# A change to a kernel

A Trainium2 kernel in raw Bass. Each change is traced through the code before it is run; then its result is given, and at the end why.

## The inputs

From the reference program:

~~~python
D_MODEL = 1024
BATCH = 1
SEQ = 256
DEPTH = 2
D_MIX = D_MODEL
SSM_WIDTH = D_MIX // 2
SSM_CH = 16
SSM_GROUPS = SSM_WIDTH // SSM_CH
SSM_STATE = 64
GM_WIDTH = D_MIX - SSM_WIDTH
GM_HEADS = 4
GM_HEAD_DIM = GM_WIDTH // GM_HEADS
GM_CHUNK = 128
D_FF = ((8 * D_MODEL // 3 + 127) // 128) * 128
IN_COLS = SSM_WIDTH + 2 * GM_WIDTH
EPS = 1e-6
DT_MIN = 1e-3
DT_MAX = 1e-1
kernel_name = "hybrid_s5_gmlp_macaron"
_drawn_inputs = setup_inputs
def setup_inputs(seed: int = 0) -> dict:
    key = jax.random.key(seed)
    ks = jax.random.split(key, 26)
    f32 = jnp.float32
    nrm = lambda k, shape, scale: scale * jax.random.normal(k, shape, f32)
    gain = lambda k, shape: 1.0 + 0.05 * jax.random.normal(k, shape, f32)
    n_idx = jnp.arange(SSM_STATE, dtype=f32)
    return {
        "x": jax.random.normal(ks[0], (BATCH, SEQ, D_MODEL), f32),
        "norm_ffn1": gain(ks[1], (DEPTH, D_MODEL)),
        "ffn1_w_in": nrm(ks[2], (DEPTH, D_MODEL, 2 * D_FF), D_MODEL ** -0.5),
        "ffn1_w_out": nrm(ks[3], (DEPTH, D_FF, D_MODEL), D_FF ** -0.5),
        "norm_mix": gain(ks[4], (DEPTH, D_MODEL)),
        "mix_w_in": nrm(ks[5], (DEPTH, D_MODEL, IN_COLS), D_MODEL ** -0.5),
        "ssm_a_re": -0.5 + nrm(ks[6], (DEPTH, SSM_GROUPS, SSM_STATE), 0.01),
        "ssm_a_im": math.pi * n_idx + nrm(ks[7], (DEPTH, SSM_GROUPS, SSM_STATE), 0.01),
        "ssm_log_dt": jax.random.uniform(ks[8], (DEPTH, SSM_GROUPS), f32,
                                         math.log(DT_MIN), math.log(DT_MAX)),
        "ssm_b_re": nrm(ks[9], (DEPTH, SSM_GROUPS, SSM_STATE, SSM_CH), (2 * SSM_CH) ** -0.5),
        "ssm_b_im": nrm(ks[10], (DEPTH, SSM_GROUPS, SSM_STATE, SSM_CH), (2 * SSM_CH) ** -0.5),
        "ssm_c_re": nrm(ks[11], (DEPTH, SSM_GROUPS, SSM_CH, SSM_STATE), (2 * SSM_STATE) ** -0.5),
        "ssm_c_im": nrm(ks[12], (DEPTH, SSM_GROUPS, SSM_CH, SSM_STATE), (2 * SSM_STATE) ** -0.5),
        "ssm_d": nrm(ks[13], (DEPTH, SSM_GROUPS, SSM_CH), 1.0),
        "ssm_glu_w": nrm(ks[14], (DEPTH, SSM_GROUPS, SSM_CH, 2 * SSM_CH), SSM_CH ** -0.5),
        "ssm_glu_b": nrm(ks[15], (DEPTH, SSM_GROUPS, 2 * SSM_CH), 0.02),
        "gm_v_gain": gain(ks[16], (DEPTH, GM_WIDTH)),
        "gm_w_s": nrm(ks[17], (DEPTH, GM_HEADS, GM_CHUNK, GM_CHUNK), 0.5 * GM_CHUNK ** -0.5),
        "gm_b_s": 1.0 + nrm(ks[18], (DEPTH, GM_HEADS, GM_CHUNK), 0.1),
        "gain_ssm_out": gain(ks[19], (DEPTH, SSM_WIDTH)),
        "gain_gm_out": gain(ks[20], (DEPTH, GM_WIDTH)),
        "mix_w_out": nrm(ks[21], (DEPTH, D_MIX, D_MODEL), D_MIX ** -0.5),
        "norm_ffn2": gain(ks[22], (DEPTH, D_MODEL)),
        "ffn2_w_in": nrm(ks[23], (DEPTH, D_MODEL, 2 * D_FF), D_MODEL ** -0.5),
        "ffn2_w_out": nrm(ks[24], (DEPTH, D_FF, D_MODEL), D_FF ** -0.5),
        "norm_final": gain(ks[25], (D_MODEL,)),
    }
def setup_inputs(seed=0):
    import zlib
    import numpy as np
    out = dict(_drawn_inputs(seed))
    spreads = {}
    factors = {'ssm_a_re': 200.0,
     'ssm_glu_b': 2.83,
     'gm_v_gain': 5.142,
     'norm_ffn2': 2.919,
     'ssm_a_im': 26.688,
     'ssm_log_dt': 26.976,
     'ssm_b_re': 35.792,
     'ssm_b_im': 36.144,
     'ssm_c_re': 36.472,
     'ssm_c_im': 36.96}
    for name, (base, spread) in spreads.items():
        noise = np.random.default_rng([zlib.crc32(name.encode()), seed]).standard_normal(out[name].shape)
        drawn = base * np.exp(spread * noise) if base else spread * noise
        out[name] = __import__('jax').numpy.asarray(drawn.astype(out[name].dtype))
    for name, factor in factors.items():
        out[name] = (out[name] * factor).astype(out[name].dtype)
    return out
~~~

## The kernel

This version passes the check below. Parts that the changes do not touch are left out, as marked.

~~~python
import math
from contextlib import ExitStack
import numpy as np
import concourse.bass as bass
from concourse import mybir
F32 = mybir.dt.float32
F32R = mybir.dt.float32r
I32 = mybir.dt.int32
ALU = mybir.AluOpType
ACT = mybir.ActivationFunctionType
AXX = mybir.AxisListType.X
DEPTH, L, D, P = 2, 256, 1024, 128
FF = 2816
KT = D // P
FT = FF // P
UB = FF // 256
G, CH, ST = 32, 16, 64
NQ = G // 2
T = 4
NC = L // T
HEADS = 4
EPS = 1e-6
RAW, RING = 3, 4
UP1, DN1 = 0, 4 * UB
IN, OUT = DN1 + FT, DN1 + FT + 12
UP2 = OUT + KT
DN2 = UP2 + 4 * UB
HALVES = DN2 + FT
UPS, DNS = (UP1, UP2), (DN1, DN2)
GAIN_OUT = 3 * KT * DEPTH
GAINS = GAIN_OUT + 2 * 4 * DEPTH
# ... lines 32 to 38 stand in the diff
    return l * HALVES + h
def residuals(l, a):
    return 4 * (4 * l + a)
def sums(l, a):
    return 3 * (4 * l + a)
def norm_no(l, i):
    return 3 * l + i
def banks_of_stages():
    roles, out = (0, 1, 2, 3), {}
    for l in range(DEPTH):
# ... lines 49 to 52 left out
    out[DEPTH, "end"] = roles
    return out
ROLES = banks_of_stages()
def build(nc, a, out):
    stack = ExitStack()
    with stack:
        def sb(name, shape, dt=F32):
            return stack.enter_context(nc.sbuf_tensor(name, shape, dt))
        def sem(name):
            return stack.enter_context(nc.semaphore(name))
        with ExitStack() as first_use:
            h_hi = first_use.enter_context(nc.sbuf_tensor("h_hi", [P, FT, L], F32R))
            h_lo = first_use.enter_context(nc.sbuf_tensor("h_lo", [P, FT, L], F32R))
# ... lines 66 to 73 left out
        with ExitStack() as first_use:
            bp = first_use.enter_context(nc.sbuf_tensor("bp", [P, 4, 2, 4, T, CH], F32))
# ... lines 76 to 83 left out
        x_hi = sb("x_hi", [P, KT, L], F32R)
        x_lo = sb("x_lo", [P, KT, L], F32R)
        sil = sb("sil", [P, 2, 2, 256])
        hid = sb("hid", [P, 2, 2, 256])
        junk = [sil[:, t].rearrange("p h m -> p (h m)") for t in range(2)]
# ... lines 89 to 95 stand in the diff
        decay = sb("decay", [P, NQ, NC])
        gw_c = sb("gw_c", [32, NQ, 2, 32])
        ws_raw = sb("ws_raw", [P, HEADS, P])
# ... lines 99 to 101 left out
        ident = sb("ident", [P, P])
        neg_half = sb("neg_half", [P, 1])
        neg_one = sb("neg_one", [P, 1])
        gain_rows = ws_p[0:GAINS, 0, :]
        gains = sb("gains", [P, GAINS])
        ssq = sb("ssq", [P, 4])
        ms_c = sb("ms_c", [P, 2])
        rstd_c = sb("rstd_c", [P, 2])
        w1 = sb("w1", [P, 2, 4, T, 2, CH])
# ... lines 111 to 128 left out
        oms = sb("oms", [P, 4])
        ors = sb("ors", [P, 4])
# ... lines 131 to 137 stand in the diff
        acc_done, x_done = sem("acc_done"), sem("x_done")
        xT_done, xhi_done, xlo_done = sem("xT_done"), sem("xhi_done"), sem("xlo_done")
        sq_done, ms_done, rstd_done = sem("sq_done"), sem("ms_done"), sem("rstd_done")
        sil_done, hid_done, hT_done = sem("sil_done"), sem("hid_done"), sem("hT_done")
        hhi_done, hlo_done = sem("hhi_done"), sem("hlo_done")
        const_done, gain_t, gain_done = sem("const_done"), sem("gain_t"), sem("gain_done")
        pool_chain = sem("pool_chain")
        small_done, w1_done, prep_mm, prep_ev = sem("small_done"), sem("w1_done"), sem("prep_mm"), sem("prep_ev")
        msb_done, ktw_done, tables_done, gw_done = sem("msb_done"), sem("ktw_done"), sem("tables_done"), sem("gw_done")
        ku_done = sem("ku_done")
        zs_done, u_done, e_done = sem("zs_done"), sem("u_done"), sem("e_done")
        rot_done, turn_done, scan_done, un_done = sem("rot_done"), sem("turn_done"), sem("scan_done"), sem("un_done")
        re_done, im_done = sem("re_done"), sem("im_done")
        v_done, vsq_done, vgm_done = sem("v_done"), sem("vsq_done"), sem("vgm_done")
        vss_done, vms_done, vrs_done, vn_done = sem("vss_done"), sem("vms_done"), sem("vrs_done"), sem("vn_done")
        ug_done, s_done, gm_done = sem("ug_done"), sem("s_done"), sem("gm_done")
        y_done, yg_done, z_done, zb_done, tanh_done, o_done, yt_done = (
# ... lines 155 to 161 stand in the diff
            return ap.unsqueeze(2).broadcast_to([ap.shape[0], ap.shape[1], n])
        def gain_of(l, i, k):
            g = (i * DEPTH + l) * KT + k
            return gains[:, g:g + 1]
        def gain_out_of(l, kind, i):
            g = GAIN_OUT + (kind * DEPTH + l) * 4 + i
            return gains[:, g:g + 1]
        def turned(pair, k):
            return bank[2 * pair + k // 2][:, (k % 2) * L:(k % 2) * L + L]
        def stage_of(i):
            return ("ffn1", "mix", "ffn2")[i]
        def came_from(l, i):
            return (l - 1, ACC_FFN2) if i == 0 else (l, (None, ACC_FFN1, ACC_SSM)[i])
        block = stack.enter_context(nc.Block())
        @block.sync
        def _(sp):
            def room(l, c):
                n = l * HALVES // 2 + c
                if n >= RAW:
                    sp.wait_ge(lo_done, 2 * (n - RAW) + 2)
                return n % RAW
            def load_up(l, j, w_in, b, kk):
                s = room(l, UPS[j] // 2 + 2 * b + kk)
                src = w_in[l].rearrange("(t p) m -> p t m", p=P)
                dst = raw[:, s, :].rearrange("p (t g m) -> p t g m", t=4, g=2)
                for g in range(2):
# ... lines 188 to 198 stand in the diff
                sp.dma_start(raw[:, s, :].rearrange("p (t m) -> p t m", t=2), src).then_inc(raw_full[s], 32)
            def load_in(l, j, kk):
                s = room(l, IN // 2 + 2 * j + kk)
                col = (0, 1024, 512)[j]
                src = a["mix_w_in"][l, kk * 512:kk * 512 + 512, col:col + 512].rearrange("(t p) m -> p t m", p=P)
                sp.dma_start(raw[:, s, :].rearrange("p (t m) -> p t m", t=4), src).then_inc(raw_full[s], 32)
            def load_ffn(l, j):
                w_in, w_out = (a["ffn1_w_in"], a["ffn2_w_in"])[j], (a["ffn1_w_out"], a["ffn2_w_out"])[j]
                p = 2 * l + j
                for b in range(UB):
                    for kk in range(2):
                        if p or b or kk:
                            load_up(l, j, w_in, b, kk)
# ... lines 212 to 216 left out
                    if p == 1 and b == 2:
                        sp.wait_ge(half_done, half(0, UP2))
# ... lines 219 to 221 left out
                if p == 2 * DEPTH - 1:
                    sp.wait_ge(half_done, half(l, UP2))
                    sp.dma_start(gfin, a["norm_final"].unsqueeze(0).broadcast_to([P, D])).then_inc(gfin_full, 16)
                for k in range(0, FT, 2):
                    load_rows(l, (DNS[j] + k) // 2, w_out, k)
            def small(dst, src, full=small_full):
                sp.dma_start(dst, src).then_inc(full, 16)
# ... lines 229 to 236 left out
            def load_c(l):
                for i, name in enumerate(("ssm_c_re", "ssm_c_im")):
# ... lines 239 to 242 left out
            def load_late(l):
                sp.wait_ge(const_done, 2)
                for i, name in enumerate(("ssm_b_re", "ssm_b_im")):
# ... lines 246 to 248 left out
                for g2 in range(2):
                    for f in range(2):
# ... lines 251 to 259 stand in the diff
                for j in range(3):
                    for kk in range(2):
                        load_in(l, j, kk)
                for k in range(0, KT, 2):
                    load_rows(l, (OUT + k) // 2, a["mix_w_out"], (k + 4) % KT)
# ... lines 265 to 275 stand in the diff
            def three(o, hi_a, lo_a, hi_b, lo_b, first, last):
                mm(o, hi_a, hi_b, start=first, stop=False)
                mm(o, hi_a, lo_b, start=False, stop=False)
                return mm(o, lo_a, hi_b, start=False, stop=last)
# ... lines 280 to 286 stand in the diff
                    k = 4 * c + j
                    ins = nc.tensor.transpose(turned(pair, j)[:, h * P:h * P + P], x[:, h, k * P:k * P + P], ident[:, :])
                    if h and j % 2:
                        ins.then_inc(xT_done, 1)
            def wide_half(l, i, h, hh, first_block, pair):
                s = half(l, h) % RING
                pe.wait_ge(lo_done, half(l, h) + 1)
                for k2 in range(2):
                    kt = 2 * hh + k2
                    if first_block:
                        pe.wait_ge(xlo_done, 8 * norm_no(l, i) + kt + 1)
                    w = slice(k2 * 512, k2 * 512 + 512)
                    for t in range(2):
# ... lines 300 to 308 stand in the diff
                pair = ROLES[l, stage_of(2 * j)][b % 2]
                if b > 1:
                    pe.wait_ge(hid_done, 2 * UB * f + 2 * (b - 2) + 2)
                for hh in range(4):
                    wide_half(l, 2 * j, UPS[j] + 4 * b + hh, hh, b == 0, pair)
                    if hh == 1 and b:
                        hidden_turn(l, j, b - 1)
            def hidden_turn(l, j, b):
                f = 2 * l + j
                t0 = ROLES[l, stage_of(2 * j)][2]
                pe.wait_ge(hid_done, 2 * UB * f + 2 * b + 2)
                if b > 1:
                    pe.wait_ge(hlo_done, UB * f + b - 1)
                for ft in range(2):
                    for h in range(2):
                        c = ft * L + h * P
                        ins = nc.tensor.transpose(bank[2 * t0 + b % 2][:, c:c + P],
                                                  hid[:, b % 2, h, ft * P:ft * P + P], ident[:, :])
                ins.then_inc(hT_done, 1)
            def rows_half(s, a_hi, a_lo, pairs, first, last):
                for c in range(2):
                    for h in range(2):
                        tok = slice(h * P, h * P + P)
                        w = slice(c * 512, c * 512 + 512)
                        ins = three(bank[2 * pairs[c] + h][:, :], a_hi[:, tok], a_lo[:, tok],
                                    w_hi[:, s, w], w_lo[:, s, w], first, last)
                return ins
            def last_rows(l, h, a_of, pairs, c, t, final):
                tok, w = slice(t * P, t * P + P), slice(c * 512, c * 512 + 512)
                for q in range(2):
                    s = half(l, h + q) % RING
                    a_hi, a_lo = a_of(q)
                    ins = three(bank[2 * pairs[c] + t][:, :], a_hi[:, tok], a_lo[:, tok],
# ... lines 342 to 361 left out
            def prep_small(p, o):
# ... lines 363 to 365 left out
                nc.tensor.transpose(o[:, 96:100], bs_p[:, :], ident[0:4, 0:4]).then_inc(prep_mm, 1)
            def prep_c(p, o):
                pe.wait_ge(c_full, p * 128 + 128)
                for i in range(2):
                    for q8 in range(2):
                        ins = nc.tensor.transpose(o[:, (2 * i + q8) * P:(2 * i + q8 + 1) * P],
                                                  c_raw[:, i, q8, :], ident[:, :])
                ins.then_inc(prep_mm, 1)
            def prep_ws(p, o):
                pe.wait_ge(prep_ev, p * PREP + 1)
                pe.wait_ge(small_done, p * 2 + 2)
                for i in range(HEADS):
                    ins = nc.tensor.transpose(o[:, i * P:(i + 1) * P], ws_p[:, i, :], ident[:, :])
                ins.then_inc(prep_mm, 1)
            def prep_group(p, n, o_w, o_m):
                pe.wait_ge(prep_ev, p * PREP + 3 + n)
                pe.wait_ge(w1_done, p * 4 + n + 1)
                for k in range(2):
                    for q in range(4):
                        nc.tensor.transpose(o_w[k][:, q * P:(q + 1) * P],
                                            w1[:, k, q].rearrange("p s g c -> p (s g c)"), ident[:, :])
                for q in range(4):
                    for r in range(2):
                        ins = mm(o_m[:, q * 32:(q + 1) * 32],
                                 w1[:, r, q].rearrange("p s g c -> p (s g c)"),
                                 cw[:, r, n * 4 + q, 0, :, :].rearrange("p g c -> p (g c)"),
                                 start=r == 0, stop=r == 1)
                ins.then_inc(prep_mm, 1)
            def ffn(l, j):
                f = 2 * l + j
                c0, c1, t0, t1_ = ROLES[l, stage_of(2 * j)]
                for b in range(UB):
                    up_block(l, j, b)
# ... lines 399 to 404 stand in the diff
                            prep_ws(f, bank[2 * t1_])
                pairs = (t1_, c1)
                if f < DEPTH:
                    pe.wait_ge(prep_ev, f * PREP + 3)
                pe.wait_ge(hid_done, 2 * UB * f + 2 * (UB - 2) + 2)
                for k in range(FT - 2):
                    h = DNS[j] + k
                    pe.wait_ge(hlo_done, UB * f + k // 2 + 1)
                    pe.wait_ge(lo_done, half(l, h) + 1)
# ... lines 414 to 421 stand in the diff
                if f < DEPTH:
                    pe.wait_ge(prep_ev, f * PREP + PREP)
                pe.wait_ge(hlo_done, UB * f + UB)
                nxt = (l, 1) if j == 0 else (l + 1, 0) if l + 1 < DEPTH else None
                stage_end(l, DNS[j] + FT - 2, lambda q: (h_hi[:, FT - 2 + q, :], h_lo[:, FT - 2 + q, :]), pairs, nxt)
            def in_block(l, b, part):
                c0, c1, t0, t1_ = ROLES[l, "mix"]
                for hh in part:
                    wide_half(l, 1, IN + 4 * b + hh, hh, b == 0, (c0, c1, c0)[b])
            def mix(l):
                c0, c1, t0, t1_ = ROLES[l, "mix"]
                e = [[bank[2 * t + hf] for hf in range(2)] for t in (t0, t1_)]
# ... lines 434 to 447 left out
                y = (bank[2 * t0], bank[2 * t0 + 1])
# ... lines 449 to 465 left out
                for hf in range(2):
# ... lines 467 to 469 left out
                    pe.wait_ge(im_done, l * 2 + hf + 1)
# ... lines 471 to 483 left out
                z = ((bank[2 * c0], bank[2 * c0 + 1]), (bank[2 * c1], bank[2 * c1 + 1]))
# ... lines 485 to 491 left out
                def out_rows(k, tile, n, pairs, first, last):
# ... lines 493 to 495 left out
                    return rows_half(half(l, h) % RING, x_hi[:, tile, :], x_lo[:, tile, :], pairs, first, last)
                pe.wait_ge(ylo_done, l * 8 + 4)
                for k in range(3):
                    out_rows(k, 4 + k, k + 1, (t0, t1_), k == 0, False).then_inc(half_done, 1)
# ... lines 500 to 505 left out
                for c in range(2):
                    for t in range(2):
                        tok, w = slice(t * P, t * P + P), slice(c * 512, c * 512 + 512)
                        ins = three(bank[2 * (t0, t1_)[c] + t][:, :], x_hi[:, 7, tok], x_lo[:, 7, tok],
                                    w_hi[:, s, w], w_lo[:, s, w], False, True)
                        ins.then_inc(half_done if c and t else acc_done, 1)
                pe.wait_ge(ylo_done, l * 8 + 8)
                for k in range(2):
# ... lines 514 to 524 stand in the diff
                mix(l)
                ffn(l, 1)
        @block.scalar
        def _(act):
            A = nc.scalar.activation
            def split(l, h):
                if h >= HALVES:
                    l, h = l + 1, h - HALVES
                if l == DEPTH:
                    return
                n = half(l, h)
                s = (n // 2) % RAW
                if n == 0:
                    act.wait_ge(first_full, 32)
                elif n % 2 == 0 or n == 1:
                    act.wait_ge(raw_full[s], (n // 2 // RAW + 1) * 32)
                if n >= RING:
                    act.wait_ge(half_done, n - RING + 1)
                A(w_hi[:, n % RING, :], raw[:, s, (n % 2) * 1024:(n % 2) * 1024 + 1024], ACT.Copy).then_inc(hi_done, 1)
            def x_split(l, i, c):
                pair = ROLES[l, stage_of(i)][2 + c]
                for j in range(4):
                    k = 4 * c + j
                    act.wait_ge(xT_done, 4 * norm_no(l, i) + k // 2 + 1)
# ... lines 549 to 555 stand in the diff
                    act.wait_ge(sq_done, 4 * norm_no(l, i) + (2 * t if l == DEPTH else t) + 1)
                A(junk[t], x[:, t, c * 512:c * 512 + 512], ACT.Square, scale=1.0 / math.sqrt(D),
                  accum_out=ssq[:, 2 * c + t:2 * c + t + 1]).then_inc(sq_done, 1)
            def norm_in(l, i, h):
                x_split(l, i, 0)
                if l + i == 0:
                    split(0, 1)
                for t in range(2):
                    squares(l, i, 0, t)
                split(l, h + 2)
                x_split(l, i, 1)
                split(l, h + 3)
                for t in range(2):
                    squares(l, i, 1, t)
            def gate(l, j, b):
# ... lines 571 to 573 left out
                if b == 0:
                    act.wait_ge(rstd_done, norm_no(l, 2 * j) + 1)
                if b > 1:
                    act.wait_ge(hid_done, 2 * UB * f + 2 * (b - 2) + 2)
                for t in range(2):
                    A(sil[:, b % 2, t, :], bank[2 * pair + t][:, 0:256], ACT.Silu,
                      scale=rstd_c[:, t:t + 1]).then_inc(sil_done, 1)
            def hidden_hi(l, j, b):
                t0 = ROLES[l, stage_of(2 * j)][2]
                act.wait_ge(hT_done, UB * (2 * l + j) + b + 1)
                A(h_hi[:, 2 * b:2 * b + 2, :].rearrange("p k c -> p (k c)"), bank[2 * t0 + b % 2][:, :],
                  ACT.Copy).then_inc(hhi_done, 1)
            def prep_small(p, o):
                act.wait_ge(prep_mm, p * PREP + 1)
                A(sv[:, :], o[:, 0:100], ACT.Copy).then_inc(prep_ev, 1)
            def prep_c(p, o):
                act.wait_ge(prep_mm, p * PREP + 2)
                A(cd[:, 0, 0].rearrange("p q c -> p (q c)"), o[:, 0:256], ACT.Copy)
                A(cd[:, 0, 1].rearrange("p q c -> p (q c)"), o[:, 256:512], ACT.Copy, scale=-1.0).then_inc(prep_ev, 1)
            def prep_ws(p, o):
                act.wait_ge(prep_mm, p * PREP + 3)
                A(ws_t[:].rearrange("p i (j n) -> p i j n", j=T),
                  o.rearrange("p (i n j) -> p i j n", i=HEADS, j=T), ACT.Copy).then_inc(prep_ev, 1)
            def prep_group(p, n, o_w, o_m):
                q = slice(n * 4, n * 4 + 4)
                act.wait_ge(prep_mm, p * PREP + 4 + n)
                for k in range(2):
                    A(eb[:, q, k, :], o_w[k].rearrange("p (q m) -> p q m", q=4), ACT.Copy)
                A(m_sb[:, q, :], o_m[:, 0:P].rearrange("p (q m) -> p q m", q=4), ACT.Copy).then_inc(prep_ev, 1)
            def ffn(l, j):
                f = 2 * l + j
                c0, c1, t0, t1_ = ROLES[l, stage_of(2 * j)]
                norm_in(l, 2 * j, UPS[j])
                for h in range(4, 4 * UB + FT + 2):
                    if h % 4 == 3 and 7 <= h < 7 + 4 * UB:
                        gate(l, j, (h - 7) // 4)
                    split(l, UPS[j] + h)
                    if h % 4 == 1 and 9 <= h < 9 + 4 * UB:
                        hidden_hi(l, j, (h - 9) // 4)
# ... lines 613 to 624 stand in the diff
                norm_in(l, 1, IN)
                for h in range(4, 7):
                    split(l, IN + h)
                act.wait_ge(rstd_done, norm_no(l, 1) + 1)
                act.wait_ge(half_done, half(l, IN + 3) + 1)
                for t in range(2):
                    A(zs(t), bank[2 * c0 + t][:, :], ACT.Copy, scale=rstd_c[:, t:t + 1]).then_inc(zs_done, 1)
                split(l, IN + 7)
                split(l, IN + 8)
                act.wait_ge(msb_done, l + 1)
                for j in range(T):
                    for s in range(j + 1):
                        r = 32 * (T - 1 - (j - s))
                        A(kt_w[32 * s:32 * s + 32, :, j, :], m_sb[r:r + 32, :, :], ACT.Copy).then_inc(ktw_done, 1)
                split(l, IN + 9)
                split(l, IN + 10)
                act.wait_ge(half_done, half(l, IN + 7) + 1)
                for t in range(2):
                    A(vg[:, t, :], bank[2 * c1 + t][:, :], ACT.Gelu_apprx_tanh, scale=rstd_c[:, t:t + 1]).then_inc(v_done, 1)
                act.wait_ge(v_done, l * 2 + 2)
                A(vn[:, :, :], vg[:, :, :], ACT.Square).then_inc(vsq_done, 1)
                split(l, IN + 11)
                split(l, OUT)
                act.wait_ge(vss_done, l + 1)
                act.wait_ge(vgm_done, l * 2 + 2)
                act.wait_ge(vrs_done, l + 1)
                for t in range(2):
                    for i in range(HEADS):
                        w = slice(i * P, i * P + P)
                        A(vn[:, t, w], vg[:, t, w], ACT.Copy,
                          scale=vrs[:, t * HEADS + i:t * HEADS + i + 1]).then_inc(vn_done, 1)
                split(l, OUT + 1)
                split(l, OUT + 2)
                act.wait_ge(half_done, half(l, IN + 11) + 1)
                for t in range(2):
                    A(ug[:, t, :], bank[2 * c0 + t][:, :], ACT.Gelu_apprx_tanh, scale=rstd_c[:, t:t + 1]).then_inc(ug_done, 1)
                split(l, OUT + 3)
                def row_sums(y, n):
                    for t in range(2):
                        if n:
                            act.wait_ge(oss_done, l * 4 + t + 1)
                        A(junk[t], y[:, t, :], ACT.Square, accum_out=oss[:, 2 * n + t:2 * n + t + 1]).then_inc(oss_done, 1)
                def y_split(pair, kind, slots):
                    for i in range(4):
                        act.wait_ge(yT_done, l * 4 + 2 * kind + i // 2 + 1)
                        A(x_hi[:, slots[i], :], turned(pair, i), ACT.Copy,
                          scale=gain_out_of(l, 1 - kind, i)).then_inc(yhi_done, 1)
                for hf in range(2):
                    act.wait_ge(y_done, l * 2 + hf + 1)
                    A(t1[:, 8 * hf:8 * hf + 8, :].rearrange("p q n -> p (q n)"), bank[2 * t0 + hf][:, :],
                      ACT.Gelu_apprx_tanh).then_inc(yg_done, 1)
                y_split(t1_, 0, SLOT_GM)
                row_sums(vg, 0)
                for hf in range(2):
                    act.wait_ge(zb_done, l * 4 + 2 * hf + 1)
                    A(t2[:, 8 * hf:8 * hf + 8, :], t2[:, 8 * hf:8 * hf + 8, :], ACT.Tanh,
                      scale=0.5).then_inc(tanh_done, 1)
                split(l, OUT + 4)
                act.wait_ge(yt_done, l * 2 + 2)
                row_sums(ug, 1)
                split(l, OUT + 5)
                y_split(c0, 1, SLOT_SSM)
                for h in range(6, KT):
# ... lines 688 to 705 stand in the diff
                ffn(l, 0)
                mix(l)
                ffn(l, 1)
# ... lines 709 to 722 stand in the diff
            def split(l, h):
                if h >= HALVES:
                    l, h = l + 1, h - HALVES
                if l == DEPTH:
                    return
                n = half(l, h)
                s = (n // 2) % RAW
                dve.wait_ge(hi_done, n + 1)
                TT(w_lo[:, n % RING, :], raw[:, s, (n % 2) * 1024:(n % 2) * 1024 + 1024],
                   w_hi[:, n % RING, :].bitcast(F32), ALU.subtract).then_inc(lo_done, 1)
            def residual(l, acc, pair, last_half, c, t, scale, final=False):
                if c and t:
                    dve.wait_ge(half_done, half(l, last_half) + 1)
                else:
                    dve.wait_ge(acc_done, sums(l, acc) + (2 * t + c if final else 2 * c + t) + 1)
                xb = x[:, t, c * 512:c * 512 + 512]
                STT(xb, bank[2 * pair + t][:, :], scale, xb, ALU.mult, ALU.add).then_inc(x_done, 1)
            def x_rest(l, i, k):
                pair = ROLES[l, stage_of(i)][2 + k // 4]
                dve.wait_ge(xhi_done, 8 * norm_no(l, i) + k // 2 * 2 + 2)
                STT(x_lo[:, k, :], turned(pair, k % 4), gain_of(l, i, k), x_hi[:, k, :].bitcast(F32),
                    ALU.mult, ALU.subtract).then_inc(xlo_done, 1)
            def mean(n, t0=0, t1=2):
                STT(ms_c[:, t0:t1], ssq[:, t0:t1], EPS, ssq[:, 2 + t0:2 + t1], ALU.add, ALU.add).then_inc(ms_done, 1)
            def norm_in(l, i, h, acc, scales, last_half):
# ... lines 748 to 755 stand in the diff
                    split(0, 1)
                else:
                    residual(before, acc, pairs[1], last_half, 1, 1, scales[1])
                x_rest(l, i, 2)
                x_rest(l, i, 3)
                split(l, h + 2)
                for k in range(4, KT):
                    x_rest(l, i, k)
                split(l, h + 3)
                dve.wait_ge(sq_done, 4 * norm_no(l, i) + 4)
                mean(norm_no(l, i))
            def hidden(l, j, b):
                f = 2 * l + j
                pair = ROLES[l, stage_of(2 * j)][b % 2]
                if b == 0:
                    dve.wait_ge(rstd_done, norm_no(l, 2 * j) + 1)
                if b > 1:
                    dve.wait_ge(hT_done, UB * f + b - 1)
                for t in range(2):
                    dve.wait_ge(sil_done, 2 * UB * f + 2 * b + t + 1)
                    STT(hid[:, b % 2, t, :], bank[2 * pair + t][:, 256:512], rstd_c[:, t:t + 1], sil[:, b % 2, t, :],
                        ALU.mult, ALU.mult).then_inc(hid_done, 1)
            def hidden_lo(l, j, b):
                t0 = ROLES[l, stage_of(2 * j)][2]
                dve.wait_ge(hhi_done, UB * (2 * l + j) + b + 1)
                TT(h_lo[:, 2 * b:2 * b + 2, :].rearrange("p k c -> p (k c)"), bank[2 * t0 + b % 2][:, :],
                   h_hi[:, 2 * b:2 * b + 2, :].rearrange("p k c -> p (k c)").bitcast(F32),
                   ALU.subtract).then_inc(hlo_done, 1)
            def ffn(l, j):
                if j == 0:
# ... lines 786 to 792 stand in the diff
                    if h % 4 == 1 and 9 <= h < 9 + 4 * UB:
                        hidden_lo(l, j, (h - 9) // 4)
            def mix(l):
                c0, c1, t0, t1_ = ROLES[l, "mix"]
                norm_in(l, 1, IN, ACC_FFN1, (0.5, 0.5), DN1 + FT - 1)
                for h in range(4, 7):
                    split(l, IN + h)
# ... lines 800 to 802 left out
                split(l, IN + 7)
                split(l, IN + 8)
                flat = "p q n -> p (q n)"
                def turn_in(hf):
                    q = slice(8 * hf, 8 * hf + 8)
                    e_re, e_im = (bank[2 * t + hf][:, :].rearrange("p (q n) -> p q n", n=NC) for t in (t0, t1_))
# ... lines 809 to 864 left out
                y_rest(t1_, 0, SLOT_GM)
                z = ((bank[2 * c0], bank[2 * c0 + 1]), (bank[2 * c1], bank[2 * c1 + 1]))
# ... lines 867 to 882 left out
                split(l, OUT + 4)
                split(l, OUT + 5)
# ... lines 885 to 887 left out
                for c in range(2):
                    for t in range(2):
                        residual(l, ACC_GM, (t0, t1_)[c], OUT + 3, c, t, ors[:, t:t + 1])
# ... lines 891 to 897 stand in the diff
            for l in range(DEPTH):
                ffn(l, 0)
                mix(l)
                ffn(l, 1)
            end = ROLES[DEPTH, "end"]
            def finish(c, t):
# ... lines 904 to 921 stand in the diff
            def link(ins):
                steps[0] += 1
                ins.then_inc(pool_chain, 1)
# ... lines 925 to 937 left out
            def norm(n):
                pool.wait_ge(ms_done, n + 1)
                inv_sqrt(rstd_c[:, :], ms_c[:, :], rstd_done)
# ... lines 941 to 968 left out
            def prep_first(p):
                pool.wait_ge(small_full, p * (LOADS * 16) + LOADS * 16)
                copy(spk[:, 2, :].rearrange("q (g p) -> q g p", g=2), spread(sraw[:, 0:2], ST))
                for j in range(T):
# ... lines 973 to 975 left out
                        copy(spk[:, 4 + f, w].rearrange("q (g e) -> q g e", g=2),
                             sraw[:, 34:98].rearrange("q (g f e) -> q g f e", g=2, f=2)[:, :, f, :])
# ... lines 978 to 984 stand in the diff
                for i in range(HEADS):
                    ins = nc.gpsimd.tensor_copy(ws_p[:, i, :].rearrange("p (j n) -> p j n", j=T),
                                                ws_raw[:, i, :].rearrange("p (n j) -> p j n", j=T))
# ... lines 988 to 990 left out
            def prep_rest(p):
# ... lines 992 to 1084 left out
                for i in range(4):
                    if i:
                        pool.wait_ge(prep_mm, p * PREP + 3 + i)
                    for g2 in range(2):
                        rows = slice(ST * g2, ST * g2 + ST)
                        dst = w1[rows, :, :, :, g2, :].rearrange("p r q s c -> p (r q s) c")
# ... lines 1091 to 1102 left out
                tt(dg, ident[96:128, 96:128].unsqueeze(1).broadcast_to([32, NQ, 32]),
# ... lines 1104 to 1111 left out
            def mix(l):
                c = slice(1, NC + 1)
                norm(norm_no(l, 1))
                pool.wait_ge(half_done, half(l, DN1 + FT - 1) + 1)
# ... lines 1116 to 1126 left out
                def state(hf):
                    q = slice(8 * hf, 8 * hf + 8)
                    pool.wait_ge(un_done, l * 8 + 4 * hf + 2)
                    nc.gpsimd.tensor_tensor(h_re[:, q, c], h_re[:, q, c], t2[:, q, :], ALU.subtract).then_inc(re_done, 1)
                    pool.wait_ge(un_done, l * 8 + 4 * hf + 4)
                    nc.gpsimd.tensor_tensor(h_im[:, q, c], h_im[:, q, c], t3[:, q, :], ALU.add).then_inc(im_done, 1)
                state(0)
# ... lines 1134 to 1142 stand in the diff
                pool.sem_inc(gw_done, 1)
                for n in range(2):
                    pool.wait_ge(oms_done, l * 2 + n + 1)
                    inv_sqrt(ors[:, 2 * n:2 * n + 2], oms[:, 2 * n:2 * n + 2], ors_done)
                norm(norm_no(l, 2))
            link(nc.gpsimd.memset(ident[:, :], 0.0))
            link(nc.gpsimd.affine_select(out=ident[:, :], in_=ident[:, :], compare_op=ALU.not_equal, fill=1.0,
# ... lines 1150 to 1154 left out
            pool.sem_inc(const_done, 1)
            for t in (w1, cw, kt_w):
# ... lines 1157 to 1164 stand in the diff
            prep_first(1)
            prep_rest(1)
            restart()
            norm(norm_no(1, 0))
# ... lines 1169 to 1177 stand in the diff
        "ssm_b_re", "ssm_b_im", "ssm_c_re", "ssm_c_im", "ssm_d", "ssm_glu_w", "ssm_glu_b", "gm_v_gain", "gm_w_s",
        "gm_b_s", "gain_ssm_out", "gain_gm_out", "mix_w_out", "norm_ffn2", "ffn2_w_in", "ffn2_w_out", "norm_final"]
# ... lines 1180 to 1189 left out
~~~

## The check

Each version is built for the chip and then run in the instruction-level simulator with its race detector on. The run must end, and the outputs must be finite and agree with the reference within bounds. A version can fail by a data race, a semaphore race, a deadlock, NaN or inf, wrong values, a read of memory that it has not written, or a refusal by the build. The simulator fills memory that was never written with NaN and refuses most reads of bytes that still belong to an earlier tile.

## Change 1, to the kernel above

~~~diff
--- before.py
+++ after.py
@@ -32,7 +32,7 @@
 PREP = 7
 LOADS = 7
 PREP_SMALL = (0, 1)
-GROUP_AT = (9, 12, 15, 18)
+GROUP_AT = ((9, 13, 16, 18), (11, 14, 16, 18))
 SLOT_GM, SLOT_SSM = (4, 5, 6, 7), (0, 1, 4, 5)
 ACC_FFN1, ACC_GM, ACC_SSM, ACC_FFN2 = range(4)
 def half(l, h):
@@ -89,7 +89,6 @@
         cw = sb("cw", [P, 2, NQ, T + 1, 2, CH])
         eb = sb("eb", [P, NQ, 2, P])
         gfin = eb[:, 0:4].rearrange("p q r m -> p (q r m)")
-        xg = hid[:, 0].rearrange("p h m -> p (h m)")
         kt_w = sb("kt_w", [P, NQ, T, 32])
         cosn = sb("cosn", [P, NQ, NC])
         sinn = sb("sinn", [P, NQ, NC])
@@ -131,7 +130,8 @@
         bank = [stack.enter_context(nc.psum_tensor(f"bank{i}", [P, 512], F32)) for i in range(8)]
         raw_full = [sem(f"raw_full{i}") for i in range(RAW)]
         first_full = sem("first_full")
-        x_full = [sem("x_full0"), sem("x_full1")]
+        x_full = [[sem(f"x_full{c}{t}") for t in range(2)] for c in range(2)]
+        gain_first = sem("gain_first")
         small_full, c_full, late_full = sem("small_full"), sem("c_full"), sem("late_full")
         gain_full, gfin_full, stored = sem("gain_full"), sem("gfin_full"), sem("stored")
         hi_done, lo_done, half_done = sem("hi_done"), sem("lo_done"), sem("half_done")
@@ -155,7 +155,7 @@
             sem("y_done"), sem("yg_done"), sem("z_done"), sem("zb_done"), sem("tanh_done"), sem("o_done"), sem("yt_done"))
         oss_done, oms_done, ors_done = sem("oss_done"), sem("oms_done"), sem("ors_done")
         yT_done, yhi_done, ylo_done = sem("yT_done"), sem("yhi_done"), sem("ylo_done")
-        fin_done, xg_done = [sem("fin_done0"), sem("fin_done1")], sem("xg_done")
+        fin_done = [sem("fin_done0"), sem("fin_done1")]
         def zs(h):
             return (t1, t2)[h][:].rearrange("p q n -> p (q n)")[:, 0:512]
         def spread(ap, n):
@@ -188,11 +188,10 @@
                     c = g * FF + b * 256
                     sp.dma_start(dst[:, :, g, :], src[:, 4 * kk:4 * kk + 4, c:c + 256]).then_inc(raw_full[s], 16)
             def load_first(w_in, k):
-                src = w_in[0].rearrange("(t p) m -> p t m", p=P)
+                src = w_in[0].rearrange("(t p) (g m) -> p t g m", p=P, g=2)
                 dst = raw[:, 0, :].rearrange("p (t g m) -> p t g m", t=4, g=2)
-                for g in range(2):
-                    sp.dma_start(dst[:, 2 * k:2 * k + 2, g, :],
-                                 src[:, 2 * k:2 * k + 2, g * FF:g * FF + 256]).then_inc((first_full, raw_full[0])[k], 16)
+                for t in range(2 * k, 2 * k + 2):
+                    sp.dma_start(dst[:, t], src[:, t, :, 0:256]).then_inc((first_full, raw_full[0])[k], 16)
             def load_rows(l, c, w, k):
                 s = room(l, c)
                 src = w[l, k * P:(k + 2) * P, :].rearrange("(t p) m -> p t m", p=P)
@@ -251,9 +250,8 @@
                         small(gw_c[g2 * CH:(g2 + 1) * CH, :, f, g2 * CH:(g2 + 1) * CH], gl[g2, f], late_full)
             xv = a["x"][0].rearrange("(h n j) d -> h j n d", j=T, n=32)
             load_first(a["ffn1_w_in"], 0)
-            sp.dma_start(x[:, 0, :], xv[0]).then_inc(x_full[0], 64)
-            for j in range(2):
-                sp.dma_start(x[32 * j:32 * j + 32, 1, :], xv[1, j]).then_inc(x_full[1], 16)
+            for c in range(2):
+                sp.dma_start(x[:, 0, c * 512:c * 512 + 512], xv[0, :, :, c * 512:c * 512 + 512]).then_inc(x_full[c][0], 16)
             load_first(a["ffn1_w_in"], 1)
             for l in range(DEPTH):
                 load_ffn(l, 0)
@@ -265,11 +263,10 @@
                 load_ffn(l, 1)
             ov = out[0].rearrange("(h n j) d -> h j n d", j=T, n=32)
             sp.wait_ge(fin_done[0], 2)
-            sp.dma_start(ov[0], x[:, 0, :]).then_inc(stored, 64)
-            sp.wait_ge(fin_done[1], 2)
-            for j in range(2):
-                sp.dma_start(ov[1, j], x[32 * j:32 * j + 32, 1, :]).then_inc(stored, 16)
-            sp.wait_ge(stored, 2 * T * 16)
+            sp.dma_start(ov[0], x[:, 0, :]).then_inc(stored, 16)
+            sp.wait_ge(fin_done[1], 1)
+            sp.dma_start(ov[1, :, :, 0:512], x[:, 1, 0:512]).then_inc(stored, 16)
+            sp.wait_ge(stored, 3 * 16)
         @block.tensor
         def _(pe):
             mm = nc.tensor.matmul
@@ -280,7 +277,7 @@
             def x_turn(l, i, c, h):
                 pair = ROLES[l, stage_of(i)][2 + c]
                 if l == 0 and i == 0:
-                    pe.wait_ge(x_full[h], 16 * T)
+                    pe.wait_ge(x_full[c][h], 16)
                 else:
                     pe.wait_ge(x_done, residuals(*came_from(l, i)) + 2 * c + h + 1)
                 for j in range(4):
@@ -300,9 +297,11 @@
                         tok = slice(t * P, t * P + P)
                         last = three(bank[2 * pair + t][:, :], x_hi[:, kt, tok], x_lo[:, kt, tok],
                                      w_hi[:, s, w], w_lo[:, s, w], kt == 0, kt == KT - 1)
-                    if first_block and kt == 0:
-                        if hh == 0:
-                            x_turn(l, i, 1, 1)
+                    if first_block and kt == 0 and l + i:
+                        x_turn(l, i, 1, 1)
+                if first_block and hh == l + i == 0:
+                    x_turn(l, i, 1, 0)
+                    x_turn(l, i, 1, 1)
                 last.then_inc(half_done, 1)
             def up_block(l, j, b):
                 f = 2 * l + j
@@ -399,6 +398,12 @@
                     if f < DEPTH:
                         if b == PREP_SMALL[f]:
                             prep_small(f, bank[2 * t1_])
+                        if f == b == 0:
+                            pe.wait_ge(gain_full, 16 * 4)
+                            nc.tensor.transpose(bank[2 * t1_ + 1][:, 0:GAINS], gain_rows,
+                                                ident[0:GAINS, 0:GAINS]).then_inc(gain_t, 1)
+                        if f == 0 and b == 1:
+                            pe.wait_ge(gain_done, 2)
                         if b == PREP_SMALL[f] + 1:
                             prep_c(f, bank[2 * t1_ + 1])
                         if b == 8:
@@ -414,8 +419,8 @@
                     rows_half(half(l, h) % RING, h_hi[:, k, :], h_lo[:, k, :], pairs, k == 0, False).then_inc(half_done, 1)
                     if k == 1:
                         hidden_turn(l, j, UB - 1)
-                    if f < DEPTH and k in GROUP_AT:
-                        n = GROUP_AT.index(k)
+                    if f < DEPTH and k in GROUP_AT[f]:
+                        n = GROUP_AT[f].index(k)
                         if n == 0:
                             pe.wait_ge(hlo_done, UB * f + UB)
                         prep_group(f, n, (bank[2 * c0], bank[2 * c0 + 1]), bank[2 * t0])
@@ -514,11 +519,11 @@
                     out_rows(4 + k, SLOT_SSM[k], 5 + k, (c1, c0), k == 0, False).then_inc(half_done, 1)
                 stage_end(l, OUT + 6, lambda q: (x_hi[:, SLOT_SSM[2 + q], :], x_lo[:, SLOT_SSM[2 + q], :]), (c1, c0), (l, 2))
             pe.wait_ge(const_done, 1)
+            pe.wait_ge(gain_first, 16)
+            nc.tensor.transpose(bank[0][:, 0:KT * DEPTH], gain_rows[0:KT * DEPTH],
+                                ident[0:KT * DEPTH, 0:KT * DEPTH]).then_inc(gain_t, 1)
             x_turn(0, 0, 0, 0)
-            pe.wait_ge(gain_full, 16 * 5)
-            nc.tensor.transpose(bank[0][:, 0:GAINS], gain_rows, ident[0:GAINS, 0:GAINS]).then_inc(gain_t, 1)
             x_turn(0, 0, 0, 1)
-            x_turn(0, 0, 1, 0)
             pe.wait_ge(gain_done, 1)
             for l in range(DEPTH):
                 ffn(l, 0)
@@ -549,7 +554,7 @@
                     A(x_hi[:, k, :], turned(pair, j), ACT.Copy, scale=gain_of(l, i, k)).then_inc(xhi_done, 1)
             def squares(l, i, c, t):
                 if l + i == 0:
-                    act.wait_ge(x_full[t], 16 * T)
+                    act.wait_ge(x_full[c][t], 16)
                 else:
                     act.wait_ge(x_done, residuals(*came_from(l, i)) + (2 * t + c if l == DEPTH else 2 * c + t) + 1)
                 if c:
@@ -613,12 +618,16 @@
                     if f < DEPTH:
                         if h == 4 * PREP_SMALL[f] + 7:
                             prep_small(f, bank[2 * t1_])
+                            if f == 0:
+                                act.wait_ge(gain_t, 2)
+                                A(gains[:, KT * DEPTH:GAINS], bank[2 * t1_ + 1][:, KT * DEPTH:GAINS],
+                                  ACT.Copy).then_inc(gain_done, 1)
                         if h == 4 * PREP_SMALL[f] + 11:
                             prep_c(f, bank[2 * t1_ + 1])
                         if h == 4 * 8 + 7:
                             prep_ws(f, bank[2 * t1_][:, :])
-                        if h - 4 * UB - 3 in GROUP_AT:
-                            prep_group(f, GROUP_AT.index(h - 4 * UB - 3),
+                        if h - 4 * UB - 3 in GROUP_AT[f]:
+                            prep_group(f, GROUP_AT[f].index(h - 4 * UB - 3),
                                        (bank[2 * c0][:, :], bank[2 * c0 + 1][:, :]), bank[2 * t0])
             def mix(l):
                 c0, c1, t0, t1_ = ROLES[l, "mix"]
@@ -688,18 +697,20 @@
                     split(l, OUT + h)
                 split(l, UP2)
                 split(l, UP2 + 1)
-            for i, name in enumerate(("norm_ffn1", "norm_mix", "norm_ffn2")):
+            act.dma_start(gain_rows[0:KT * DEPTH, :],
+                          a["norm_ffn1"].rearrange("l (t p) -> (l t) p", p=P)).then_inc(gain_first, 16)
+            xv = a["x"][0].rearrange("(h n j) d -> h j n d", j=T, n=32)
+            for c in range(2):
+                act.dma_start(x[:, 1, c * 512:c * 512 + 512], xv[1, :, :, c * 512:c * 512 + 512]).then_inc(x_full[c][1], 16)
+            for i, name in ((1, "norm_mix"), (2, "norm_ffn2")):
                 act.dma_start(gain_rows[i * KT * DEPTH:(i + 1) * KT * DEPTH, :],
                               a[name].rearrange("l (t p) -> (l t) p", p=P)).then_inc(gain_full, 16)
             for i, name in enumerate(("gain_ssm_out", "gain_gm_out")):
                 first = GAIN_OUT + i * 4 * DEPTH
                 act.dma_start(gain_rows[first:first + 4 * DEPTH, :],
                               a[name].rearrange("l (t p) -> (l t) p", p=P)).then_inc(gain_full, 16)
-            xv = a["x"][0].rearrange("(h n j) d -> h j n d", j=T, n=32)
-            for j in range(2, T):
-                act.dma_start(x[32 * j:32 * j + 32, 1, :], xv[1, j]).then_inc(x_full[1], 16)
             act.wait_ge(gain_t, 1)
-            A(gains[:, :], bank[0][:, 0:GAINS], ACT.Copy).then_inc(gain_done, 1)
+            A(gains[:, 0:KT * DEPTH], bank[0][:, 0:KT * DEPTH], ACT.Copy).then_inc(gain_done, 1)
             act.wait_ge(gain_done, 1)
             split(0, 0)
             for l in range(DEPTH):
@@ -709,14 +720,9 @@
             for t in range(2):
                 for c in range(2):
                     squares(DEPTH, 0, c, t)
-            act.wait_ge(xg_done, 1)
-            act.wait_ge(rstd_done, 3 * DEPTH + 2)
-            act.wait_ge(sq_done, 12 * DEPTH + 4)
-            A(x[:, 1, 512:1024], xg, ACT.Copy, scale=rstd_c[:, 1:2]).then_inc(fin_done[1], 1)
             ov = out[0].rearrange("(h n j) d -> h j n d", j=T, n=32)
             act.wait_ge(fin_done[1], 2)
-            for j in range(2, T):
-                act.dma_start(ov[1, j], x[32 * j:32 * j + 32, 1, :]).then_inc(stored, 16)
+            act.dma_start(ov[1, :, :, 512:1024], x[:, 1, 512:1024]).then_inc(stored, 16)
         @block.vector
         def _(dve):
             TT, TS, STT = nc.vector.tensor_tensor, nc.vector.tensor_scalar, nc.vector.scalar_tensor_tensor
@@ -748,8 +754,10 @@
                 if l + i:
                     pairs = ROLES[l, stage_of(i)]
                     before = l - 1 if i == 0 else l
-                    for c, t in ((0, 0), (0, 1), (1, 0)):
-                        residual(before, acc, pairs[c], last_half, c, t, scales[t])
+                    residual(before, acc, pairs[0], last_half, 0, 0, scales[0])
+                    split(l, h + 1)
+                    residual(before, acc, pairs[0], last_half, 0, 1, scales[1])
+                    residual(before, acc, pairs[1], last_half, 1, 0, scales[0])
                 x_rest(l, i, 0)
                 x_rest(l, i, 1)
                 if l + i == 0:
@@ -786,7 +794,7 @@
                     norm_in(l, 0, UPS[j], ACC_FFN2, (0.5, 0.5), DN2 + FT - 1)
                 else:
                     norm_in(l, 2, UPS[j], ACC_SSM, (ors[:, 2:3], ors[:, 3:4]), OUT + KT - 1)
-                for h in range(4, 4 * UB + FT + 2):
+                for h in range(4, 4 * UB + FT + 1):
                     if h % 4 == 3 and 7 <= h < 7 + 4 * UB:
                         hidden(l, j, (h - 7) // 4)
                     split(l, UPS[j] + h)
@@ -891,7 +899,6 @@
                 split(l, OUT + 6)
                 split(l, OUT + 7)
                 split(l, UP2)
-                split(l, UP2 + 1)
                 dve.wait_ge(ors_done, l * 2 + 2)
             split(0, 0)
             dve.wait_ge(gain_done, 1)
@@ -904,18 +911,20 @@
                 dve.wait_ge(rstd_done, 3 * DEPTH + t + 1)
                 w = slice(c * 512, c * 512 + 512)
                 STT(x[:, t, w], x[:, t, w], rstd_c[:, t:t + 1], gfin[:, w], ALU.mult, ALU.mult).then_inc(fin_done[t], 1)
+            dve.wait_ge(gfin_full, 16)
             for t in range(2):
                 for c in range(2):
                     residual(DEPTH - 1, ACC_FFN2, end[c], DN2 + FT - 1, c, t, 0.5, True)
-                if t == 0:
-                    dve.wait_ge(sq_done, 12 * DEPTH + 2)
-                    mean(3 * DEPTH, 0, 1)
-            dve.wait_ge(gfin_full, 16)
-            finish(0, 0)
+                    if c == 1 and t == 0:
+                        dve.wait_ge(sq_done, 12 * DEPTH + 2)
+                        mean(3 * DEPTH, 0, 1)
+                    if c == 0 and t == 1:
+                        finish(0, 0)
+            finish(1, 0)
             dve.wait_ge(sq_done, 12 * DEPTH + 4)
             mean(3 * DEPTH, 1, 2)
-            finish(1, 0)
             finish(0, 1)
+            finish(1, 1)
         @block.gpsimd
         def _(pool):
             steps = [0]
@@ -978,7 +987,7 @@
                 ins = nc.gpsimd.tensor_copy(bs_p[:].rearrange("i (j n) -> i j n", j=T),
                                             bs_raw[:].rearrange("i (n j) -> i j n", j=T))
                 ins.then_inc(small_done, 1)
-                pool.wait_ge(gain_t, 1)
+                pool.wait_ge(gain_t, 2)
                 link(nc.gpsimd.affine_select(out=ws_raw[:, :, :], in_=ws_raw[:, :, :],
                                              compare_op=ALU.is_ge, fill=0.0, base=0,
                                              pattern=[[0, HEADS], [-1, P]], channel_multiplier=1))
@@ -1134,9 +1143,9 @@
                 pool.wait_ge(vsq_done, l + 1)
                 for t in range(2):
                     nc.gpsimd.tensor_tensor(vg[:, t, :], vg[:, t, :], vgain[:, :], ALU.mult).then_inc(vgm_done, 1)
-                state(1)
                 pool.wait_ge(vms_done, l + 1)
                 inv_sqrt(vrs[:, :], vms[:, :], vrs_done)
+                state(1)
                 pool.wait_ge(vrs_done, l + 1)
                 gw_block(2)
                 gw_block(3)
@@ -1157,8 +1166,8 @@
                 v = t[:].rearrange(("p a b c d e -> p (a b c d e)" if len(t.shape) == 6 else "p a b c -> p (a b c)"))
                 link(nc.gpsimd.memset(v, 0.0))
             restart()
+            norm(norm_no(0, 0))
             prep_first(0)
-            norm(norm_no(0, 0))
             prep_rest(0)
             restart()
             mix(0)
@@ -1169,9 +1178,6 @@
             mix(1)
             pool.wait_ge(ms_done, 3 * DEPTH + 1)
             inv_sqrt(rstd_c[:, 0:1], ms_c[:, 0:1], rstd_done)
-            pool.wait_ge(gfin_full, 16)
-            pool.wait_ge(x_done, residuals(DEPTH - 1, ACC_FFN2) + 4)
-            nc.gpsimd.tensor_tensor(xg, x[:, 1, 512:1024], gfin[:, 512:1024], ALU.mult).then_inc(xg_done, 1)
             pool.wait_ge(ms_done, 3 * DEPTH + 2)
             inv_sqrt(rstd_c[:, 1:2], ms_c[:, 1:2], rstd_done)
 _INS = ["x", "norm_ffn1", "ffn1_w_in", "ffn1_w_out", "norm_mix", "mix_w_in", "ssm_a_re", "ssm_a_im", "ssm_log_dt",
~~~

### Trace

**1. Hunks in order.**
- `GROUP_AT` becomes one tuple per `f`.
- `xg` and `xg_done` go; `x_full` becomes `[c][t]`; `gain_first` is new.
- `load_first` issues one DMA per `t`.
- SP loads `x[:, 0]` in two column halves.
- Three stores, `stored` total 48.
- `x_turn` waits `x_full[c][h]`.
- The first stage's `c = 1` turns move after `hh == 0`.
- PE: second gain transpose into `bank[2*t1_+1]` (`gain_full`, `gain_t`, `gain_done`).
- PE: `GROUP_AT[f]`.
- PE prologue: 16-row transpose into `bank[0]`.
- ACT: `squares` wait, second gain copy, `GROUP_AT[f]`.
- ACT: reordered DMAs, 16-column copy, final scale removed, one store.
- DVE: `split(l, h+1)` moves into `norm_in`; the loop is one trip shorter; `split(l, UP2+1)` goes; the ending is reordered.
- Pool: `gain_t` 2; `state(1)` after `inv_sqrt(vrs)`; `norm` before `prep_first(0)`; the `xg` block goes.

**2. Loads.** In `load_first`, `dst[:, t]` and `src[:, t, :, 0:256]` are both [128, 2, 256], and the `g` step is 2816 = `FF`. k = 0 gives t = 0, 1 and `first_full` = 32. k = 1 gives t = 2, 3 and `raw_full[0]` = 32. These match `split` for n = 0 and n = 1.

Each `x_full[c][t]` receives one DMA of 16 and is waited at 16, the full count that the Trainium skill's "DMA: Bandwidth & Descriptors" requires. `x_turn(c, h)` reads tiles 4c..4c+3, which are columns c·512..c·512+511 of half h. `squares` reads the same block. The split over `j` lies on the DRAM side; the SBUF side is a plain 128-partition slice.

**3. First turns.** `hh == l + i == 0` is a chained test, true only for l = i = hh = 0. `xT_done` counts 1, 2 from `x_turn(0,0,0,1)` and 3, 4 from `x_turn(0,0,1,1)`, as `k // 2 + 1` expects.

Can hh = 0 depend on the delayed turns? It needs `lo_done` 1 and `xlo_done` 1, 2. These come from `split(0, 0)`, which uses no turn, and from `x_rest` 0 and 1 and `xhi_done` 2, fed by c = 0. No cycle forms. `then_inc(half_done, 1)` still attaches to the matmul `last`.

**4. First gains.** The transpose takes [16, 128] with a 16×16 identity and writes [128, 16] after `gain_first` 16 and `const_done` 1. ACT waits `gain_t` 1 and copies columns 0:16. `gain_of(l, 0, k)` is index l·8+k ≤ 15, so stage 0 is covered. PE's `pe.wait_ge(gain_done, 1)` stands before the first matmul, which frees `bank[0]`.

**5. Second gains.** `GAINS` = 48 + 16 = 64. `gain_full` now has 2 + 2 DMAs, and the wait is 64. Rows 0:16 were covered by `gain_first`.

Is `bank[2*t1_+1]` still being read? It holds turned tiles 6 and 7. In hh = 3 PE waits `xlo_done` 8, and `x_rest(7)` waited `xhi_done` 8, so both readers have finished. ACT reads columns 16:64 after `gain_t` 2, all written by that transpose. `prep_c` overwrites this bank at b = 1, behind `pe.wait_ge(gain_done, 2)`.

The first use of `gains[:, 16:]` is `x_split(0, 1, 0)`. It waits `xT_done` 5, raised by a transpose that PE issues after that same `gain_done` 2 wait. DVE follows through `xhi_done`.

`gain_rows` aliases `ws_p`. Pool's copies into `ws_p` stand after `pool.wait_ge(gain_t, 2)`.

**6. Cycle through Pool?** Pool raises the first `small_done` before it waits `gain_t` 2. `prep_ws` waits p·2+2, which leaves count 1 for that first increment. The waits of PE's `prep_small` (363–365) are left out.

`norm(0)` now comes first and needs `ms_done` 1, hence `sq_done` 4 and splits 2 and 3 (`raw_full[1]`, no `half_done` wait since n < 4). None of these needs `prep_first`. ACT at h = 7 runs `gate` (needs `rstd_done` 1), `split(7)`, then waits `prep_mm` 1 and `gain_t` 2, both raised right after block 0. The chain runs forward only. `restart` and `inv_sqrt` are left out.

**7. Moved split.** 4·UB + FT = 66. The loop now ends at h = 66:
- For ffn1 that is IN = 66, and `norm_in(l, 1, IN)` adds 67.
- For ffn2 it is UP2 + 66 = 152 = `HALVES`, the next layer's half 0, and `norm_in(l+1, 0, UP1)` adds half 1.
- `mix` ends at UP2 = 86, and `norm_in(l, 2, UP2)` adds 87.

Every n appears once and in order, so `lo_done` keeps its meaning. The dropped h = 67 lay outside both the `hidden` (< 51) and `hidden_lo` (< 53) ranges.

Split 67 waits `hi_done` 68. ACT's split needs `half_done` 64, reached at k = 19, the last loop trip before `stage_end`. Split 87 needs `half_done` 84, reached by the second SSM `out_rows` (OUT+5 = 83). The first residual needs only halves up to 65 or 85. `stage_end` is left out, but its callers pass only those last two halves.

**8. `GROUP_AT[f]`.** Both uses sit under `f < DEPTH`, so the index is 0 or 1. ACT's group for k runs at h = k + 47, after split DN+k+3, which needs `half_done` DN+k. For k = 16 that holds before PE reaches k = 18 and waits `prep_ev` 5. For k = 18, h = 65 ≤ 67. The order n = 0..3 is the same on both engines.

**9. Ending.** The residual order stays (0,0), (1,0), (0,1), (1,1). `sq_done` 25 and 26 fill `ssq` columns 0 and 2, which `mean(6, 0, 1)` reads after waiting 26.

`finish(0, 0)` and `finish(1, 0)` wait `rstd_done` 7. Their same-engine read of x is fenced through `x_done` → ACT → `sq_done` 26, and ACT's reads of `x[:, 0]` have ended. `finish(0, 1)` and `finish(1, 1)` follow `sq_done` 28 and `rstd_done` 8. `gfin_full` 16 precedes all four. The removed blocks took the waits on `xg_done`, `x_done` and `sq_done` 28 with them; DVE's own `sq_done` 28 wait covers the new writer.

`fin_done[1]` has two increments, both from DVE, whose queue the Trainium skill's "PSUM — Partial Sum Buffer" gives as strict FIFO. Count 1 is therefore columns 0:512, which is what SP stores. ACT waits 2. `stored` totals 3 × 16 = 48. All four quarters are scaled once and stored once.

**10. `state(1)` moved.** Pool now waits `vms_done` before `state(1)`. A cycle needs DVE to wait, directly or through another engine, on `re_done` or `im_done` of half 1 ahead of `vms`; lines 809–864 are left out. `state(1)` keeps both `un_done` waits. It now directly precedes `gw_block(2)` with only the `vrs_done` wait between them. The buffers `gw_block` touches are left out, and the printed lines show no overlap with `h_re`, `h_im`, `t2` or `t3`.

**11. Weighing.** No printed line yields a race, a miscount or a cycle, and the arithmetic is equivalent. The riskiest new access is the reuse of `bank[2*t1_+1]` for the second gains. It is closed before by `xlo_done` 8 and after by `pe.wait_ge(gain_done, 2)`. The remaining doubt lies in the unseen neighbours of `state(1)`. The version is expected to pass.

Verdict before the run: it passes the check (chance of passing: 77 in 100).

### Result

The version failed with a data race.

~~~text
RaceCondition: Serialization hazard (Pool instruction with Q7 core 4 writing SBUF partitions 64-79 then Pool instruction with Q7 core 0 writing SBUF partitions 64-79): the earlier instruction is Pool instruction #306 and engine Pool is only synchronized with Pool instructions through #304 when the current instruction issues; two Q7 cores both reading, or both writing, the same 16 SBUF partitions at the same time can corrupt data and hang the Pool engine (seen on trn2 hardware). Make the Pool engine wait for the earlier instruction's completion before it issues the current one.
Earlier instruction:
I-8772 :  PL TensorTensor wait:S[un_done]>=8 out=[dt.float32@h_im_set+521:[[1040, 128], [65, 8], [1, 64]]] in=[dt.float32@h_im_set+521:[[1040, 128], [65, 8], [1, 64]], dt.float32@t3_set+512:[[1024, 128], [1, 512]]] op=AluOpType.add  update:S[im_done]++1
Current instruction:
I-8774 :  PL TensorCopy wait:S[vrs_done]>=1 out=[dt.float32@gw_set+262208:[[4096, 32], [128, 32], [1, 32]]] in=[dt.float32@gw_c_set:[[1024, 32], [1, 1024]]]  update:S[pool_chain]++1
~~~

## Trying a fix

In layer 0 (`un_done` 8, `vrs_done` 1) Pool instruction #306 is the `h_im` add of `state(1)`: 128 partitions, so core 4 writes 64-79. The current `TensorCopy` is the first write of `gw_block(2)`: byte offset 262208 = 64·4096 + 64, so its output starts at partition 64 and core 0 writes 64-79. The buffers differ, but two cores may not write the same partitions together. Moving `state(1)` below `inv_sqrt(vrs...)` set it off: before, the `vrs_done` wait counted an instruction behind `state(1)`; now it likely reaches only #304. The repair must make Pool wait for #306. Each `state` raises `im_done` once, so `l * 2 + 2` counts exactly that add. A wait placed behind `state(1)` keeps the new order; no other printed move shows this slip.

~~~diff
--- before.py
+++ after.py
@@ -1147,4 +1147,5 @@
                 inv_sqrt(vrs[:, :], vms[:, :], vrs_done)
                 state(1)
+                pool.wait_ge(im_done, l * 2 + 2)
                 pool.wait_ge(vrs_done, l + 1)
                 gw_block(2)
~~~

Completion of the `h_im` add covers the `h_re` add before it, since each core works through its instructions in order, so `gw_block(2)` starts with no core still in `state(1)`. The count is 2 in layer 0 and 4 in layer 1, raised by Pool itself ahead of the wait, so no new cycle arises. The remaining risk is a second fault in layer 1 or the reordered ending, which the stopped run may not have reached. Chance of passing: 88 in 100.

The patched version passed the check.

The run confirms that the `im_done` wait closes the reported hazard and that the rest of the change passes with it; the patched version was not run on a chip. The patch cures the fault and gives up any overlap of `state(1)` with the copy. The wait could also stand directly above `gw_block(2)`. "byte offset 262208" is wrong: 262208 counts fp32 elements, as the steps do. Calling the copy the "first write of `gw_block(2)`" rests on a left-out body.

## Why change 1 failed

The deciding rule comes from the message: two Q7 cores must not both read, or both write, the same 16 SBUF partitions at once, even in different tensors. The Trainium skill's "GPSIMD Engine Reference" states that consecutive Pool instructions are no barrier between cores. The message says that such an overlap can corrupt data and hang the Pool engine, as seen on trn2 hardware. Before the change, Pool's wait on its own `inv_sqrt` result was also the fence behind `state(1)`.

The trace in hindsight. Step 10 reached the place and closed it on the wrong test. It noted that `state(1)` "now directly precedes `gw_block(2)` with only the `vrs_done` wait between them", then rested on "the printed lines show no overlap with `h_re`, `h_im`, `t2` or `t3`". It assumed that only shared buffers need ordering between Pool instructions, and never asked who raises `vrs_done`.

The printed lines answer that: `inv_sqrt(vrs[:, :], vms[:, :], vrs_done)` stands in the Pool block, two lines above the wait. The body of `inv_sqrt` is left out, so that its Pool instructions raise the semaphore handed to it is read from the call; the message agrees, since it has Pool synchronized through #304 at a copy that waits for `vrs_done`. A wait by Pool on its own semaphore directly before `gw_block(2)` is a fence, and the move put the two `tensor_tensor` instructions of `state(1)` behind what that fence counts. The body of `gw_block` is left out, so its partitions could not be read there; the missing fence could.

Step 11's "No printed line yields a race" therefore does not hold. Step 8 also misstates a count: PE's group at k = 18 has n = 3, so `pe.wait_ge(prep_ev, p * PREP + 3 + n)` waits `prep_ev` 6 for f = 0, not 5. ACT's group for k = 16 raises exactly that count, so the order still holds. The patched version passed with those lines unchanged.

To carry over. When Pool instructions are reordered, check what each wait by Pool on a semaphore that Pool raises still counts. Before a Pool compute instruction issues, a wait by Pool or an explicit drain of Pool must have covered every earlier one in which a different core reads the partitions that a core now reads, or writes those that a core now writes, even when the tensors differ.
